# A change to a kernel

A Trainium2 kernel in Tile for eight cores. Each change is traced through the code before it is run; then its result is given, and at the end why.

## The inputs

From the reference program:

~~~python
D_MODEL = 1024
BATCH = 1
SEQ = 512
DEPTH = 1
N_BRANCH = 3
POOL_WINDOWS = (2, 4, 8, 16)
POOL_WIDTH = D_MODEL // 2
POOL_GROUP = POOL_WIDTH // len(POOL_WINDOWS)
CONV_WIDTH = D_MODEL // 2
CONV_K = 3
HEAD_DIM = 64
ATTN_GROUPS = ((128, 1), (512, 4), (2048, 16))
HEADS_PER_GROUP = 4
N_HEADS = HEADS_PER_GROUP * len(ATTN_GROUPS)
ATTN_WIDTH = N_HEADS * HEAD_DIM
ATTN_OUT = HEADS_PER_GROUP * HEAD_DIM
ATTN_BLOCK = 128
D_FF = 4 * D_MODEL
EPS = 1e-6
MASK_VALUE = -1e30
OFF_POOL = 0
OFF_CONV_B = OFF_POOL + POOL_WIDTH
OFF_CONV_C = OFF_CONV_B + CONV_WIDTH
OFF_CONV_X = OFF_CONV_C + CONV_WIDTH
OFF_Q = OFF_CONV_X + CONV_WIDTH
OFF_K = OFF_Q + ATTN_WIDTH
OFF_V = OFF_K + ATTN_WIDTH
OFF_GATE = OFF_V + ATTN_WIDTH
IN_COLS = OFF_GATE + N_BRANCH * D_MODEL
kernel_name = "hybrid_pool_conv_dilated_attn_block"
_drawn_inputs = setup_float32
def setup_float32(seed: int = 0) -> dict:
    key = jax.random.key(0)
    ks = jax.random.split(key, 17)
    L, D = DEPTH, D_MODEL
    def nrm(k, shape, fan_in):
        return jax.random.normal(k, shape, jnp.float32) * (fan_in ** -0.5)
    def gain(k, shape):
        return 1.0 + 0.02 * jax.random.normal(k, shape, jnp.float32)
    return {
        "x": jax.random.normal(ks[0], (BATCH, SEQ, D), jnp.float32),
        "norm_mix": gain(ks[1], (L, D)),
        "w_in": nrm(ks[2], (L, D, IN_COLS), D),
        "b_gate": 0.01 * jax.random.normal(ks[3], (L, N_BRANCH * D), jnp.float32),
        "pool_mix": nrm(ks[4], (L, len(POOL_WINDOWS), POOL_GROUP, POOL_GROUP), POOL_GROUP),
        "pool_scale": gain(ks[5], (L, POOL_WIDTH)),
        "conv_w": nrm(ks[6], (L, CONV_K, CONV_WIDTH), CONV_K),
        "q_gain": gain(ks[7], (L, HEAD_DIM)),
        "k_gain": gain(ks[8], (L, HEAD_DIM)),
        "w_pool_up": nrm(ks[9], (L, POOL_WIDTH, D), POOL_WIDTH),
        "w_conv_out": nrm(ks[10], (L, CONV_WIDTH, D), CONV_WIDTH),
        "w_attn_up": nrm(ks[11], (L, ATTN_OUT, D), ATTN_OUT),
        "w_o": nrm(ks[12], (L, D, D), D),
        "norm_mlp": gain(ks[13], (L, D)),
        "w_ff1": nrm(ks[14], (L, D, D_FF), D),
        "w_ff2": nrm(ks[15], (L, D_FF, D), D_FF),
    }
def setup_float32(seed=0):
    import zlib
    import numpy as np
    out = dict(_drawn_inputs(seed))
    spreads = {}
    factors = {'norm_mix': 2.752,
     'b_gate': 21.853,
     'pool_scale': 28.255,
     'q_gain': 30.061,
     'k_gain': 30.652,
     'norm_mlp': 12.317}
    for name, (base, spread) in spreads.items():
        noise = np.random.default_rng([zlib.crc32(name.encode()), seed]).standard_normal(out[name].shape)
        drawn = base * np.exp(spread * noise) if base else spread * noise
        out[name] = __import__('jax').numpy.asarray(drawn.astype(out[name].dtype))
    for name, factor in factors.items():
        out[name] = (out[name] * factor).astype(out[name].dtype)
    return out
def setup_inputs():
    return {k: jnp.asarray(v).astype(jnp.bfloat16) for k, v in setup_float32(0).items()}
~~~

## The kernel

This version passes the check below.

~~~python
import ml_dtypes
import numpy as np
import concourse.bass as bass
from concourse import mybir
BF = mybir.dt.bfloat16
F32 = mybir.dt.float32
F16 = mybir.dt.float16
ALU = mybir.AluOpType
AF = mybir.ActivationFunctionType
AX = mybir.AxisListType
ET = mybir.EngineType
GROUPS = [list(range(8))]
ALL = ("core_a", "core_b", "hbm")
NEG = -1e30
EPS = 1e-6
def input_shard_spec():
    return {
        "x": (None, ALL, None),
        "conv_w": (None, None, ALL),
        "w_pool_up": (None, None, ALL),
        "w_conv_out": (None, None, ALL),
        "w_attn_up": (None, None, ALL),
        "w_o": (None, None, ALL),
        "w_ff1": (None, None, ALL),
        "w_ff2": (None, None, ALL),
    }
def _constants():
    bf = ml_dtypes.bfloat16
    ident = np.eye(128, dtype=np.float32)
    l = np.arange(128)
    dl = l[:, None] - l[None, :]
    def m0(drho):
        rel = 4 * dl + drho
        return np.where((rel >= 0) & (rel <= 128), 0.0, NEG)
    m1 = np.where(dl >= 0, 0.0, NEG)
    m2 = np.where((dl >= 0) & (dl % 4 == 0), 0.0, NEG)
    tab = np.stack([m0(1), m0(0), m0(-1), m1, m2], 1)
    band = np.zeros((4, 128, 288), np.float32)
    for g in range(4):
        w = 2 ** (g + 1)
        s = np.arange(128)[:, None]
        t = np.arange(144)[None, :]
        inw = (t - s >= 0) & (t - s < w)
        first = inw / np.minimum(t + 1, w)
        rest = inw / w
        d = (t == s) * 1.0
        band[g, :, :144] = first - d
        band[g, :, 144:] = rest - d
    return ident.astype(bf), tab.reshape(128, 640).astype(bf), band.astype(bf)
def kernel(tc, ins, outs):
    nc = tc.nc
    out = outs[0]
    c_id, c_msk, c_band = (nc.inline_tensor(a, name=f"const{i}") for i, a in enumerate(_constants()))
    with (
        tc.sbuf_pool(name="w", bufs=1) as wp,
        tc.sbuf_pool(name="work", bufs=2) as sp,
        tc.psum_pool(name="mm", bufs=4) as pm,
        tc.psum_pool(name="tp", bufs=2) as pt,
        tc.psum_pool(name="sc", bufs=1) as ps,
    ):
        manual = tc.manual_schedule(engines={ET.PE, ET.Activation, ET.DVE, ET.Pool, ET.SP})
        manual.__enter__()
        ident = wp.tile([128, 128], BF, name="ident")
        xo = wp.tile([64, 1024], BF, name="xo")
        nc.sync.dma_start(out=xo[:], in_=ins["x"][0])
        vnm = wp.tile([8, 128], BF, name="vnm")
        nc.sync.dma_start(out=ident[:], in_=c_id[:, :])
        nc.gpsimd.dma_start(out=vnm[:], in_=ins["norm_mix"][0].rearrange("(a p) -> a p", p=128))
        wiq = ins["w_in"][0].rearrange("(a p) n -> p a n", p=128)
        wq = wp.tile([128, 8, 9, 64], BF, name="wq")
        pid_a = nc.scalar.partition_id()
        for g in range(3):
            nc.scalar.dma_start(out=wq[:, :, g, :], in_=wiq[:, :, bass.ds(2816 + g * 256 + (pid_a // 2) * 64, 64)])
        pid = nc.sync.partition_id()
        warm = wp.tile([128, 512], BF, name="warm")
        nc.vector.memset(warm[:], 0.0)
        epst = wp.tile([128, 1], F32, name="epst")
        nc.vector.memset(epst[:], EPS / 4096)
        onesb = wp.tile([128, 128], BF, name="onesb")
        nc.vector.memset(onesb[:], 1.0)
        oneh = wp.tile([1, 1], F16, name="oneh")
        nc.vector.memset(oneh[:], 1.0)
        scr = wp.tile([128, 1], F32, name="scr")
        nc.scalar.activation(scr[:], epst[:], AF.Sqrt)
        j = pid // 2
        par = pid % 2
        wcb = wp.tile([128, 8, 2, 64], BF, name="wcb")
        wxp = wp.tile([128, 8, 2, 64], BF, name="wxp")
        def head(base, g, slot):
            off = base + g * 256 + j * 64
            nc.sync.dma_start(out=wq[:, :, slot, :], in_=wiq[:, :, bass.ds(off, 64)])
        tab = wp.tile([128, 5, 128], BF, name="tab")
        msk = wp.tile([128, 2, 6, 128], BF, name="msk")
        band = wp.tile([128, 288], BF, name="band")
        wg = wp.tile([128, 3, 8, 128], BF, name="wg")
        mix = wp.tile([128, 4, 128], BF, name="mix")
        pup = wp.tile([128, 4, 128], BF, name="pup")
        wpc = wp.tile([128, 8, 128], BF, name="wpc")
        wat = wp.tile([128, 4, 128], BF, name="wat")
        wo = wp.tile([128, 8, 128], BF, name="wo")
        def gate_load(e):
            nc.sync.dma_start(out=wg[:, e], in_=wiq[:, :, bass.ds(4352 + e * 1024 + pid * 128, 128)])
        vec = wp.tile([32, 128], BF, name="vec")
        nc.gpsimd.memset(vec[:], 0.0)
        for row, v in ((26, "q_gain"), (27, "k_gain")):
            nc.sync.dma_start(out=vec[row : row + 1].rearrange("o (h f) -> o h f", h=2), in_=ins[v][:, :].unsqueeze(1).to_broadcast([1, 2, 64]))
        nc.sync.dma_start(out=vec[16:20, :], in_=ins["pool_scale"][0].rearrange("(a p) -> a p", p=128))
        nc.sync.dma_start(out=vec[23:26, 0:64], in_=ins["conv_w"][0])
        nmlp = ins["norm_mlp"][0].rearrange("(a p) -> a p", p=128)
        nc.sync.dma_start(out=vec[8:9, :], in_=nmlp[bass.ds(pid, 1), :])
        bg = ins["b_gate"][0].rearrange("(e n) -> e n", e=3)
        nc.sync.dma_start(out=vec[20:23, :], in_=bg[:, bass.ds(pid * 128, 128)])
        pid_v = nc.vector.partition_id()
        par_v = pid_v % 2
        ident2 = wp.tile([128, 128], BF, name="ident2")
        ue = wp.tile([64, 6, 128], BF, name="ue")
        nc.vector.memset(ue[:, 0:2, 0:1], 0.0)
        w1 = [wp.tile([128, 8, 256], BF, name=f"w1{h}") for h in range(2)]
        w1s = ins["w_ff1"][0].rearrange("(a p) n -> p a n", p=128)
        w2 = [wp.tile([128, 8, 2, 128], BF, name=f"w2{h}") for h in range(2)]
        w2s = ins["w_ff2"][0].rearrange("(r h p a) n -> h p r (a n)", r=8, h=2, a=2)
        def late(dst, src, mark):
            nc.gpsimd.memset(mark, 0.0)
            nc.sync.dma_start(out=dst, in_=src)
        hn = [wp.tile([128, 8, 4, 64], BF, name=f"hn{h}") for h in range(2)]
        rxa = wp.tile([128, 8, 64], F16, name="rxa")
        rsd = wp.tile([128, 8, 64], BF, name="rsd")
        pcs = wp.tile([128, 2, 2, 128], BF, name="pcs")
        pca = [wp.tile([128, 8, 256], BF, name=f"pca{r}") for r in range(2)]
        ys = [wp.tile([128, 128], BF, name=f"ys{r}") for r in range(2)]
        ya = [wp.tile([128, 8, 128], BF, name=f"ya{r}") for r in range(2)]
        ms = [wp.tile([128, 256], BF, name=f"ms{r}") for r in range(2)]
        ma = [wp.tile([128, 8, 256], BF, name=f"ma{r}") for r in range(2)]
        x1s = [wp.tile([128, 256], BF, name=f"x1s{r}") for r in range(2)]
        x1g = [wp.tile([128, 256], BF, name=f"x1g{r}") for r in range(2)]
        x1a = [wp.tile([128, 8, 256], BF, name=f"x1a{r}") for r in range(2)]
        sss = [wp.tile([128, 2], F32, name=f"sss{r}") for r in range(2)]
        ssa = [wp.tile([128, 8, 2], F32, name=f"ssa{r}") for r in range(2)]
        hid = [[wp.tile([128, 256], BF, name=f"hid{r}{m}") for m in range(4)] for r in range(2)]
        hida = [[wp.tile([128, 8, 256], BF, name=f"hida{r}{m}") for m in range(4)] for r in range(2)]
        fin = [wp.tile([128, 128], BF, name=f"fin{t}") for t in range(4)]
        fo = [wp.tile([128, 8, 128], BF, name=f"fo{t}") for t in range(4)]
        x1t = [wp.tile([128, 2, 128], BF, name=f"x1t{r}") for r in range(2)]
        shared = [*hn, rxa, rsd, *pca, *ya, *ma, *x1a, *ssa, *sum(hida, []), *fo]
        with tc.collective(replica_groups=GROUPS, shared_outs=[t[:] for t in shared], sems=31) as cc:
            sems = iter(cc.sems)
            def send(dst, src, **kw):
                s = next(sems)
                n = cc.remote_dma_broadcast_einops(dst, src, remote_sem=s, **kw)
                cc.wait_inc(s, n, acquire=[dst])
            AG = dict(repeat="R p f -> S p R f")
            mm = nc.tensor.matmul
            wps0 = pm.tile([128, 512], F32, name="wps0", tag="mm")
            def keep_warm(n, cols=256):
                for i in range(n):
                    mm(wps0[:, 0:cols], lhsT=warm[:, 0:128], rhs=warm[:, 0:cols], start=True, stop=True, skip_group_check=True)
            keep_warm(5, 512)
            tpa = pt.tile([128, 8, 64], BF, name="tpa", tag="tp")
            for k in range(8):
                nc.tensor.transpose(tpa[:, k, :], xo[:, 128 * k : 128 * k + 128], ident[0:64, 0:64])
            vnp = pm.tile([128, 8], BF, name="vnp", tag="mm")
            nc.tensor.transpose(vnp[:], vnm[:], ident[0:8, 0:8])
            gmix = wp.tile([128, 8], F32, name="gmix")
            nc.vector.tensor_copy(gmix[:], vnp[:])
            tpb = pt.tile([128, 8, 64], BF, name="tpb", tag="tp")
            for k in range(8):
                nc.tensor.transpose(tpb[:, k, :], xo[:, 128 * k : 128 * k + 128], ident[0:64, 0:64])
            xg = [wp.tile([128, 4, 64], BF, name=f"xg{h}") for h in range(2)]
            for h in range(2):
                nc.vector.tensor_tensor(xg[h][:].rearrange("p k (q l) -> p k q l", q=4), tpa[:, 4 * h : 4 * h + 4].rearrange("p k (l q) -> p k q l", q=4), gmix[:, 4 * h : 4 * h + 4].unsqueeze(2).unsqueeze(3).to_broadcast([128, 4, 4, 16]), ALU.mult)
                send(hn[h][:].rearrange("p R a b -> p R (a b)"), xg[h][:].rearrange("p a b -> p (a b)"), **AG)
            sqT = wp.tile([128, 8, 64], BF, name="sqT")
            nc.scalar.activation(sqT[:].rearrange("p k (q l) -> p k q l", q=4), tpb[:].rearrange("p k (l q) -> p k q l", q=4), AF.Square)
            ssp = pm.tile([128, 64], F32, name="ssp", tag="mm")
            for k in range(8):
                mm(ssp[:], lhsT=onesb[:], rhs=sqT[:, k], start=k == 0, stop=k == 7)
            rt = wp.tile([128, 64], F32, name="rt")
            nc.scalar.activation(rt[:], ssp[:], AF.Sqrt, bias=epst[:], scale=1.0 / (1024 * 4096))
            rxs = wp.tile([128, 64], F16, name="rxs")
            with nc.allow_low_precision(reason="11-bit row scales"):
                nc.vector.reciprocal(rxs[:], rt[:])
            send(rxa[:], rxs[:], **AG)
            xraw = wp.tile([128, 8, 64], BF, name="xraw")
            nc.scalar.copy(xraw[:].rearrange("p k (q l) -> p k q l", q=4), tpb[:].rearrange("p k (l q) -> p k q l", q=4))
            nc.vector.tensor_scalar(ident2[:], ident[:], 2.0, None, ALU.mult)
            keep_warm(3, 512)
            def cols(base, dst):
                nc.sync.dma_start(out=dst, in_=wiq[:, :, bass.ds(base + pid * 64, 64)])
            nc.gpsimd.memset(wxp[0:1, 0, 0, 0:1], 0.0)
            cols(1536, wxp[:, :, 0, :])
            cols(0, wxp[:, :, 1, :])
            for g in range(3):
                head(2048, g, 3 + g)
            nc.sync.dma_start(out=tab[:], in_=c_msk[:, :].rearrange("p (a b) -> p a b", a=5))
            nc.sync.dma_start(out=band[:], in_=c_band[bass.ds(j, 1)].rearrange("o p f -> (o p) f"))
            cols(1024, wcb[:, :, 0, :])
            cols(512, wcb[:, :, 1, :])
            for g in range(3):
                head(3584, g, 6 + g)
            gate_load(2)
            nc.sync.dma_start(out=mix[:], in_=ins["pool_mix"][0].rearrange("g c d -> c g d"))
            nc.sync.dma_start(out=pup[:], in_=ins["w_pool_up"][0].rearrange("(g p) n -> p g n", p=128))
            gate_load(0)
            nc.sync.dma_start(out=wat[0:64], in_=ins["w_attn_up"][0].rearrange("(a p) n -> p a n", p=64))
            nc.sync.dma_start(out=wpc[64:128], in_=ins["w_conv_out"][0].rearrange("(a p) n -> p a n", p=64))
            gate_load(1)
            pid_g = nc.gpsimd.partition_id()
            par_g = pid_g % 2
            for r in range(2):
                nc.gpsimd.tensor_copy(msk[:, r, 0:2], tab[:, 1 - r : 3 - r])
                nc.gpsimd.tensor_copy(msk[:, r, 2:4], tab[:, bass.ds(2 - 2 * par_g, 1)].to_broadcast([128, 2, 128]))
                nc.gpsimd.tensor_copy(msk[:, r, 4:6], tab[:, 3:5])
            hT = [wp.tile([128, 8, 2, 128], BF, name=f"hT{r}") for r in range(2)]
            for h in range(2):
                for q in range(2):
                    for r in range(2):
                        off = ((par_v if q == 0 else 1 - par_v) * 2 + r) * 16
                        nc.vector.tensor_copy(
                            hT[r][:, 4 * h : 4 * h + 4, q].rearrange("p k (R l) -> p k R l", l=16),
                            hn[h][:, :, :, bass.ds(off, 16)].rearrange("p R k l -> p k R l"),
                        )
            ebo = wp.tile([128, 4], F32, name="ebo")
            rxo = wp.tile([128, 4], F32, name="rxo")
            rxb = wp.tile([128, 512], F16, name="rxb")
            def own(r, k, q):
                return hT[r][:, k, q, :]
            vv = wp.tile([128, 2, 3, 2, 64], BF, name="vv")
            vo = wp.tile([128, 2, 2, 64], BF, name="vo")
            ss_t, rn_t = {}, {}
            def rms_sum(key, src, n):
                sq = sp.tile([128, n, 64], F32, name=f"qsq{n}")
                nc.scalar.activation(sq[:], src, AF.Square)
                ss = ss_t[key] = wp.tile([128, n], F32, name=f"ss{key}")
                nc.vector.tensor_reduce(ss[:], sq[:], AX.X, ALU.add)
            def rms_root(key, bias):
                ss = ss_t[key]
                for lo, hi, b in bias:
                    nc.scalar.activation(ss[:, lo:hi], ss[:, lo:hi], AF.Sqrt, bias=ebo[:, b : b + 1], scale=1.0 / 64)
            def rms_scale(key, dst, src, n):
                rn = wp.tile([128, n], F32, name=f"rn{key}")
                nc.vector.reciprocal(rn[:], ss_t[key][:])
                nc.vector.tensor_tensor(dst, src, rn[:].unsqueeze(2).to_broadcast([128, n, 64]), ALU.mult)
            nk = [wp.tile([128, 3, 64], BF, name=f"nk{r}") for r in range(2)]
            nq = [wp.tile([128, 3, 64], BF, name=f"nq{r}") for r in range(2)]
            no = wp.tile([128, 2, 64], BF, name="no")
            kall = wp.tile([128, 6, 128], BF, name="kall")
            qall = [wp.tile([128, 2, 128], BF, name=f"qall{r}") for r in range(2)]
            qk = [pm.tile([128, 3, 64], F32, name="qk", tag="mm") for r in range(2)]
            qo = pm.tile([128, 2, 64], F32, name="qo", tag="mm")
            for h in range(2):
                for r in range(2):
                    for k in range(4 * h, 4 * h + 4):
                        mm(qk[r][:], lhsT=own(r, k, 0), rhs=wq[:, k, 0:3, :], start=k == 0, stop=k == 7)
                for r in range(2):
                    for k in range(4 * h, 4 * h + 4):
                        mm(qo[:, r], lhsT=own(r, k, 1), rhs=wq[:, k, 0, :], start=k == 0 and r == 0, stop=k == 7, skip_group_check=True)
            nc.vector.tensor_copy(rxb[:].rearrange("c (q R l) -> c q R l", q=4, R=8), rxa[:].rearrange("c R (q l) -> c q R l", q=4))
            rms_sum("k0", qk[0][:], 3)
            rxt = pt.tile([128, 4], F32, name="rxt", tag="tp")
            for q in range(4):
                mm(rxt[:, q : q + 1], lhsT=rxb[0:1, 128 * q : 128 * q + 128], rhs=oneh[:], start=q == 0, stop=q == 3, skip_group_check=True)
            rms_sum("k1", qk[1][:], 3)
            vps = pt.tile([128, 32], BF, name="vps", tag="tp")
            nc.tensor.transpose(vps[:], vec[:], ident[0:32, 0:32])
            vt = wp.tile([128, 32], F32, name="vt")
            nc.vector.tensor_copy(vt[:], vps[:])
            gain = wp.tile([128, 1], F32, name="gain")
            nc.vector.scalar_tensor_tensor(gain[:], vt[:, 26:27], 0.125, vt[:, 27:28], ALU.mult, ALU.mult)
            for q in range(2):
                off = (par_v if q == 0 else 1 - par_v) * 2
                nc.vector.tensor_scalar(rxo[:, 2 * q : 2 * q + 2], rxt[:, bass.ds(off, 2)], 1.0 / 64, None, ALU.mult)
            ri = wp.tile([128, 4], F32, name="ri")
            nc.vector.reciprocal(ri[:], rxo[:])
            nc.vector.scalar_tensor_tensor(ebo[:], ri[:], EPS, ri[:], ALU.mult, ALU.mult)
            rms_sum("o", qo[:], 2)
            rms_root("k0", [(0, 3, 0)])
            rms_root("k1", [(0, 3, 1)])
            rms_root("o", [(0, 1, 2), (1, 2, 3)])
            rms_scale("k0", nk[0][:], qk[0][:], 3)
            rms_scale("k1", nk[1][:], qk[1][:], 3)
            rms_scale("o", no[:], qo[:], 2)
            def hk(k):
                return hn[k // 4][:, :, k % 4, :]
            def zmm(t, w, ks):
                for k in ks:
                    mm(t[:], lhsT=w(k), rhs=hk(k).rearrange("c R (q l) -> c q R l", q=4), start=k == 0, stop=k == 7)
            def nat(ap):
                return ap.rearrange("c (l p r) -> c r p l", p=2, r=2)
            def res(ap):
                return ap.rearrange("c (q l) -> c q l", q=4)
            def flat(ap):
                return ap.rearrange("p a b -> p (a b)")
            wx = lambda k: flat(wxp[:, k])
            wc = lambda k: flat(wcb[:, k])
            def turnq(r, copy):
                tq = pt.tile([128, 2, 128], BF, name="tq", tag="tp")
                nc.tensor.transpose(tq[:, 0], flat(nq[r][:, 0:2]), ident[:])
                nc.tensor.transpose(tq[:, 1], flat(nq[r][:, 1:3]), ident[:])
                copy(qall[r][:, 0], tq[:, 0])
                copy(qall[r][64:128, 1], tq[64:128, 1])
            pr, den, pT = {}, {}, {}
            def scores_mm(r):
                s = ps.tile([128, 1024], F32, name="s")
                mm(s[:, 0:512], lhsT=qall[r][0:64, 0, :], rhs=flat(kall[0:64, 0:4]), start=True, stop=True, skip_group_check=True)
                mm(s[:, 512:640], lhsT=qall[r][64:128, 0, :], rhs=kall[64:128, r, :], start=True, stop=False, skip_group_check=True)
                mm(s[:, 640:768], lhsT=qall[r][64:128, 1, :], rhs=kall[64:128, 4 + r, :], start=False, stop=True, skip_group_check=True)
                return s
            def softmax(r, s):
                nm = sp.tile([128, 1], F32, name="nm")
                sn = sp.tile([128, 768], F32, name="sn")
                nc.vector.tensor_tensor_reduce(
                    out=sn[:], in0=s[:, 0:768], in1=flat(msk[:, r]), scale=-1.0, scalar=3e38, op0=ALU.add, op1=ALU.min, accum_out=nm[:]
                )
                pr[r] = sp.tile([128, 768], BF, name="pr")
                den[r] = sp.tile([128, 1], F32, name="den")
                nc.scalar.activation(pr[r][:], sn[:], AF.Exp, bias=nm[:], scale=-1.0, accum_out=den[r][:])
            pn = {}
            def scale(r):
                rd = sp.tile([128, 1], F32, name="rd")
                nc.vector.reciprocal(rd[:], den[r][:])
                pn[r] = sp.tile([128, 768], BF, name="pn")
                nc.vector.tensor_scalar(pn[r][:], pr[r][:], rd[:], None, ALU.mult)
            def turn(r):
                tpp = pt.tile([128, 6, 128], BF, name="tpp", tag="tp")
                for i in range(6):
                    nc.tensor.transpose(tpp[:, i, :], pn[r][:, 128 * i : 128 * i + 128], ident[:])
                pT[r] = sp.tile([128, 6, 128], BF, name="pT")
                nc.scalar.copy(pT[r][:], tpp[:])
            def weigh(r):
                yp = pm.tile([128, 128], F32, name="yp", tag="mm")
                vs = [vv[:, 0, 0], vv[:, 1, 0], vo[:, 0], vo[:, 1], vv[:, r, 1], vv[:, r, 2]]
                for i in range(6):
                    mm(yp[:], lhsT=flat(vs[i]), rhs=pT[r][:, i, :], start=i == 0, stop=i == 5)
                nc.scalar.copy(ys[r][:], yp[:])
                send(ya[r][:], ys[r][:], **AG)
            zxp = pm.tile([128, 512], F32, name="z", tag="mm")
            zmm(zxp, wx, range(8))
            up = wp.tile([64, 512], BF, name="up")
            nc.vector.scalar_tensor_tensor(up[:].rearrange("c (l q) -> c q l", q=4), res(zxp[64:128]), 1.0 / 64, res(rxb[64:128]), ALU.mult, ALU.mult)
            xs = wp.tile([64, 512], BF, name="xs")
            nc.vector.scalar_tensor_tensor(xs[:], zxp[0:64], 1.0 / 64, rxb[0:64], ALU.mult, ALU.mult)
            qq = [pm.tile([128, 3, 64], F32, name="qq", tag="mm") for r in range(2)]
            def queries(r):
                for k in range(8):
                    mm(qq[r][:], lhsT=own(r, k, 0), rhs=wq[:, k, 3:6, :], start=k == 0, stop=k == 7)
            queries(0)
            tk = pt.tile([128, 6, 128], BF, name="tk", tag="tp")
            for r in range(2):
                nc.tensor.transpose(tk[:, r], flat(nk[r][:, 0:2]), ident[:])
                nc.tensor.transpose(tk[:, 4 + r], flat(nk[r][:, 1:3]), ident[:])
                nc.tensor.transpose(tk[0:64, 2 + r], no[:, r], ident[:])
            tu = pt.tile([128, 4, 64], BF, name="tu", tag="tp")
            for i in range(4):
                nc.tensor.transpose(tu[:, i, :], up[:, 128 * i : 128 * i + 128], ident[0:64, 0:64])
            queries(1)
            rms_sum("q0", qq[0][:], 3)
            nc.vector.tensor_scalar(kall[:, 0:2], tk[:, 0:2], gain[:], None, ALU.mult)
            rms_root("q0", [(0, 3, 0)])
            rms_scale("q0", nq[0][:], qq[0][:], 3)
            ut = wp.tile([128, 4, 64], BF, name="ut")
            nc.scalar.copy(ut[:], tu[:])
            rms_sum("q1", qq[1][:], 3)
            rms_root("q1", [(0, 3, 1)])
            nc.vector.tensor_scalar(kall[0:64, 2:4], tk[0:64, 2:4], gain[0:64], None, ALU.mult)
            nc.vector.tensor_scalar(kall[64:128, 4:6], tk[64:128, 4:6], gain[64:128], None, ALU.mult)
            rms_scale("q1", nq[1][:], qq[1][:], 3)
            nc.scalar.activation(scr[:], epst[:], AF.Exp)
            zcb = pm.tile([128, 512], F32, name="z", tag="mm")
            zmm(zcb, wc, range(0, 3))
            turnq(0, nc.vector.tensor_copy)
            pd = pm.tile([64, 512], F32, name="pd", tag="mm")
            for i in range(4):
                n = 144 if i < 3 else 128
                bo = 0 if i == 0 else 144
                mm(
                    pd[:, 128 * i : 128 * i + n], lhsT=ut[:, i, :], rhs=band[:, bo : bo + n],
                    start=i == 0, stop=i == 3, skip_group_check=True,
                )
            zmm(zcb, wc, range(3, 5))
            turnq(1, nc.scalar.copy)
            softmax(0, scores_mm(0))
            nc.scalar.copy(pcs[0:64], nat(pd[:]))
            zmm(zcb, wc, range(5, 8))
            cbn = wp.tile([128, 512], BF, name="cbn")
            nc.vector.scalar_tensor_tensor(cbn[:], zcb[:], 1.0 / 64, rxb[:], ALU.mult, ALU.mult)
            nc.vector.tensor_tensor(flat(ue[:, 2:6]), cbn[0:64], xs[:], ALU.mult)
            nc.vector.tensor_copy(ue[:, 0:2, 1:128], ue[:, 4:6, 0:127])
            def values(r):
                b = pm.tile([128, 3, 64], F32, name="qv", tag="mm")
                for k in range(8):
                    mm(b[:], lhsT=own(r, k, 0), rhs=wq[:, k, 6:9, :], start=k == 0, stop=k == 7)
                nc.scalar.activation(vv[:, r], b[:].unsqueeze(2).to_broadcast([128, 3, 2, 64]), AF.Copy, scale=rxo[:, r : r + 1])
            values(0)
            scale(0)
            s1 = scores_mm(1)
            values(1)
            turn(0)
            o = pm.tile([128, 2, 64], F32, name="qvo", tag="mm")
            for r in range(2):
                for k in range(8):
                    mm(o[:, r], lhsT=own(r, k, 1), rhs=wq[:, k, 6, :], start=k == 0 and r == 0, stop=k == 7 and r == 1, skip_group_check=True)
            for r in range(2):
                nc.scalar.activation(vo[:, r], o[:, r].unsqueeze(1).to_broadcast([128, 2, 64]), AF.Copy, scale=rxo[:, 2 + r : 3 + r])
            cv = wp.tile([64, 3, 4, 128], BF, name="cv")
            for i in range(3):
                nc.vector.tensor_scalar(cv[:, i], ue[:, i : i + 4], vt[0:64, 23 + i : 24 + i], None, ALU.mult)
            nc.vector.tensor_tensor(cv[:, 1], cv[:, 1], cv[:, 0], ALU.add)
            nc.vector.tensor_tensor(cv[:, 2], cv[:, 2], cv[:, 1], ALU.add)
            nc.vector.tensor_tensor(
                pcs[64:128].rearrange("c r p l -> c p r l"), cv[:, 2].rearrange("c (p r) l -> c p r l", p=2),
                cbn[64:128].rearrange("c (p r l) -> c p r l", p=2, r=2), ALU.mult,
            )
            tm = pt.tile([128, 4, 128], BF, name="tm", tag="tp")
            for g in range(4):
                nc.tensor.transpose(tm[:, g, :], mix[:, g, :], ident[:])
            mT = wp.tile([128, 4, 128], BF, name="mT")
            nc.scalar.copy(mT[:], tm[:])
            softmax(1, s1)
            send(rsd[:], xraw[:], rearrange="R p S f -> S p R f")
            nc.gpsimd.tensor_copy(wat[64:128], wat[0:64])
            pus = wp.tile([128, 4, 128], BF, name="pus")
            nc.gpsimd.tensor_tensor(pus[:], pup[:], vt[:, 16:20].unsqueeze(2).to_broadcast([128, 4, 128]), ALU.mult)
            bgh = wp.tile([128, 3], F32, name="bgh")
            nc.vector.tensor_scalar(bgh[:], vt[:, 20:23], 0.5, None, ALU.mult)
            ghalf = wp.tile([128, 1], F32, name="ghalf")
            nc.vector.tensor_scalar(ghalf[:], vt[:, 8:9], 0.5, None, ALU.mult)
            tg = {}
            def gate(r, e):
                z = pm.tile([128, 256], F32, name="zg", tag="mm")
                for k in range(8):
                    mm(z[:], lhsT=wg[:, e, k], rhs=hk(k).rearrange("c R (p r l) -> c r p R l", p=2, r=2)[:, r], start=k == 0, stop=k == 7)
                zn = sp.tile([128, 256], F32, name="zn")
                nc.vector.scalar_tensor_tensor(
                    zn[:].rearrange("c (p l) -> c p l", p=2), z[:].rearrange("c (p l) -> c p l", p=2), 1.0 / 64,
                    rxb[:].rearrange("c (p r l) -> c r p l", p=2, r=2)[:, r], ALU.mult, ALU.mult,
                )
                tg[r, e] = sp.tile([128, 256], BF, name=f"tg{e}")
                nc.scalar.activation(tg[r, e][:], zn[:], AF.Tanh, bias=bgh[:, e : e + 1], scale=0.5)
            def spread_pc(r):
                send(pca[r][:], pcs[:, r].rearrange("c p l -> c (p l)"), **AG)
            spread_pc(0)
            gate(0, 2)
            scale(1)
            weigh(0)
            spread_pc(1)
            late(wo[:], ins["w_o"][0].rearrange("(a p) n -> p a n", p=128), wo[0:1, 0, 0:1])
            gate(0, 0)
            for h in range(2):
                wps = pm.tile([64, 4, 128], F32, name="wps", tag="mm")
                for i in range(4):
                    R = 4 * h + i
                    mm(
                        wps[:, i, :], lhsT=mT[:, R // 2, 64 * (R % 2) : 64 * (R % 2) + 64], rhs=pus[:, R // 2, :], start=i == 0, stop=i == 3, skip_group_check=True
                    )
                nc.scalar.copy(wpc[0:64, 4 * h : 4 * h + 4], wps[:])
            gate(0, 1)
            def branches(r):
                za = [pm.tile([128, 128], F32, name="za", tag="mm") for p in range(2)]
                for i in range(4):
                    for p in range(2):
                        mm(za[p][:], lhsT=wat[64 * p : 64 * p + 64, i, :], rhs=ya[r][64 * p : 64 * p + 64, 2 * i + p, :], start=i == 0, stop=i == 3)
                mat = []
                for p in range(2):
                    mat.append(sp.tile([128, 128], BF, name=f"mat{p}"))
                    nc.vector.scalar_tensor_tensor(mat[p][:], tg[r, 2][:, 128 * p : 128 * p + 128], 1.0, za[p][:], ALU.add, ALU.mult)
                for p in range(2):
                    c = slice(128 * p, 128 * p + 128)
                    zp = pm.tile([128, 128], F32, name="zp", tag="mm")
                    zc = pm.tile([128, 128], F32, name="zc", tag="mm")
                    for R in range(8):
                        mm(zp[:], lhsT=wpc[0:64, R, :], rhs=pca[r][0:64, R, c], start=R == 0, stop=R == 7)
                        mm(zc[:], lhsT=wpc[64:128, R, :], rhs=pca[r][64:128, R, c], start=R == 0, stop=R == 7)
                    mp = sp.tile([128, 128], BF, name="mp")
                    mc = sp.tile([128, 128], BF, name="mc")
                    mpa = sp.tile([128, 128], BF, name="mpa")
                    nc.vector.scalar_tensor_tensor(mp[:], tg[r, 0][:, c], 1.0, zp[:], ALU.add, ALU.mult)
                    nc.vector.tensor_tensor(mpa[:], mp[:], mat[p][:], ALU.add)
                    nc.vector.scalar_tensor_tensor(mc[:], tg[r, 1][:, c], 1.0, zc[:], ALU.add, ALU.mult)
                    nc.vector.tensor_tensor(ms[r][:, c], mc[:], mpa[:], ALU.add)
                    send(ma[r][:, :, c], ms[r][:, c], **AG)
            def late_w2(h):
                late(w2[h][:].rearrange("p r a n -> p r (a n)"), w2s[h], w2[h][0:1, 0, 0, 0:1])
            zo_t = {}
            def residual(r):
                zo_t[r] = [pt.tile([128, 128], F32, name="zo", tag="tp")[:] for p in range(2)]
                for p in range(2):
                    mm(zo_t[r][p], lhsT=ident2[:], rhs=rsd[:].rearrange("c R (q l) -> c q R l", q=4)[:, 2 * p + r], start=True, stop=False, skip_group_check=True)
            def outproj(r):
                for p in range(2):
                    c = slice(128 * p, 128 * p + 128)
                    zo = zo_t[r][p]
                    for R in range(8):
                        mm(zo, lhsT=wo[:, R, :], rhs=ma[r][:, R, c], start=False, stop=R == 7, skip_group_check=True)
                    nc.scalar.activation(x1g[r][:, c], zo, AF.Copy, scale=ghalf[:])
                    send(x1a[r][:, :, c], x1g[r][:, c], **AG)
                    nc.vector.tensor_scalar(x1s[r][:, c], zo, 0.5, None, ALU.mult)
            sqx = wp.tile([128, 512], BF, name="sqx")
            def squares(r):
                nc.vector.tensor_tensor(sqx[:, 256 * r : 256 * r + 256], x1s[r][:], x1s[r][:], ALU.mult)
            def owncols(r):
                tx = pt.tile([128, 2, 128], BF, name="tx", tag="tp")
                for p in range(2):
                    nc.tensor.transpose(tx[:, p, :], x1s[r][:, 128 * p : 128 * p + 128], ident[:])
                nc.scalar.copy(x1t[r][:], tx[:])
            branches(0)
            late(w1[0][:], w1s[:, :, 0:256], w1[0][0:1, 0, 0:1])
            turn(1)
            gate(1, 2)
            weigh(1)
            late(w1[1][:], w1s[:, :, 256:512], w1[1][0:1, 0, 0:1])
            gate(1, 0)
            gate(1, 1)
            residual(0)
            outproj(0)
            late_w2(0)
            branches(1)
            late_w2(1)
            squares(0)
            owncols(0)
            r2 = wp.tile([128, 4], F32, name="r2")
            def ff1(r, m):
                f = pm.tile([128, 256], F32, name="f", tag="mm")
                for R in range(8):
                    mm(f[:], lhsT=w1[m // 2][:, R, m % 2 :: 2], rhs=x1a[r][:, R, :], start=R == 0, stop=R == 7)
                rl = sp.tile([128, 256], BF, name="rl")
                nc.scalar.activation(rl[:], f[:], AF.Relu)
                nc.vector.tensor_tensor(hid[r][m][:], rl[:], rl[:], ALU.mult)
            def spread(r, m):
                send(hida[r][m][:], hid[r][m][:], **AG)
            def rowsums(r):
                pss = pt.tile([128, 2], F32, name="pss", tag="tp")
                for p in range(2):
                    c = 256 * r + 128 * p
                    mm(pss[:, p : p + 1], lhsT=sqx[:, c : c + 128], rhs=onesb[:, 0:1], start=p == 0, stop=p == 1, skip_group_check=True)
                nc.vector.tensor_copy(sss[r][:], pss[:])
                send(ssa[r][:], sss[r][:], **AG)
            def rowscale(r):
                ssr = wp.tile([128, 2], F32, name=f"ssr{r}")
                nc.vector.tensor_reduce(ssr[:], ssa[r][:].rearrange("p a b -> p b a"), AX.X, ALU.add)
                nc.vector.tensor_scalar(ssr[:], ssr[:], 1.0 / 1024, EPS, ALU.mult, ALU.add)
                nc.vector.reciprocal(r2[:, 2 * r : 2 * r + 2], ssr[:])
            def ff2(t, n=1):
                r, p = t // 2, t % 2
                w = 128 // n
                for h in range(n):
                    c = slice(w * h, w * h + w)
                    f2 = pm.tile([128, w], F32, name="f2", tag="mm")
                    for m in range(4):
                        for R in range(8):
                            mm(f2[:], lhsT=hida[r][m][:, R, 128 * p : 128 * p + 128], rhs=w2[m // 2][:, R, m % 2, c], start=m + R == 0, stop=m + R == 10)
                    nc.vector.scalar_tensor_tensor(fin[t][:, c], f2[:], r2[:, t : t + 1], x1t[r][:, p, c], ALU.mult, ALU.add)
                    send(fo[t][:, :, c], fin[t][:, c], **AG)
            def store(t, eng=nc.sync):
                r, p = t // 2, t % 2
                orow = out[0].rearrange("(l rho) d -> rho l d", rho=4)[2 * p + r]
                eng.dma_start(out=orow, in_=fo[t][:].rearrange("p a b -> p (a b)"))
            ff1(0, 0)
            spread(0, 0)
            rowsums(0)
            residual(1)
            ff1(0, 1)
            ff1(0, 2)
            outproj(1)
            spread(0, 1)
            squares(1)
            spread(0, 2)
            ff1(0, 3)
            spread(0, 3)
            rowscale(0)
            owncols(1)
            rowsums(1)
            for m in range(4):
                ff1(1, m)
                spread(1, m)
            rowscale(1)
            ff2(0)
            ff2(1)
            store(0)
            ff2(2)
            store(1)
            ff2(3, 2)
            store(2, nc.gpsimd)
            store(3)
        manual.__exit__(None, None, None)
~~~

## The check

Each version is built for the chip and then run in the instruction-level simulator with its race detector on. The run must end, and the outputs must be finite and agree with the reference within bounds. A version can fail by a data race, a semaphore race, a deadlock, NaN or inf, wrong values, a read of memory that it has not written, or a refusal by the build. The simulator fills memory that was never written with NaN and refuses most reads of bytes that still belong to an earlier tile. Tile gives a tile its slot at its first write; tiles of one tag take their slots in the order in which the code first writes them, while other ready work may be reordered; a deadlock over slots is found when the kernel is built.

## Change 1, to the kernel above

~~~diff
--- before.py
+++ after.py
@@ -2,6 +2,7 @@
 import numpy as np
 import concourse.bass as bass
 from concourse import mybir
+from concourse.replica_groups import PhysicalAddress, get_dma_mask_from_physical, logical_to_physical_core_id
 BF = mybir.dt.bfloat16
 F32 = mybir.dt.float32
 F16 = mybir.dt.float16
@@ -517,6 +518,17 @@
             late_w2(1)
             squares(0)
             owncols(0)
+            def gather(dst, src):
+                sem = next(sems)
+                for arm in tc.SwitchCoreId([ET.Pool], n=128):
+                    base = arm.logical - arm.logical % 8
+                    rank = arm.logical - base
+                    phys = [logical_to_physical_core_id(base + r, arm.node_id_4) for r in range(8)]
+                    pa = PhysicalAddress.from_phys(phys[0], node_id=arm.node_id_4)
+                    masks = [get_dma_mask_from_physical(p, phys[0]) for p in phys]
+                    cc.remote_dma(dst[:, rank, :], src, remote_sem=sem, pid=pa.pnc, routing_id=pa.rid, dma_engine_mask=masks[rank])
+                    if rank == 0:
+                        cc.wait_inc(sem, sum(bin(m).count("1") for m in masks), acquire=[dst])
             r2 = wp.tile([128, 4], F32, name="r2")
             def ff1(r, m):
                 f = pm.tile([128, 256], F32, name="f", tag="mm")
@@ -549,7 +561,7 @@
                         for R in range(8):
                             mm(f2[:], lhsT=hida[r][m][:, R, 128 * p : 128 * p + 128], rhs=w2[m // 2][:, R, m % 2, c], start=m + R == 0, stop=m + R == 10)
                     nc.vector.scalar_tensor_tensor(fin[t][:, c], f2[:], r2[:, t : t + 1], x1t[r][:, p, c], ALU.mult, ALU.add)
-                    send(fo[t][:, :, c], fin[t][:, c], **AG)
+                gather(fo[t][:], fin[t][:])
             def store(t, eng=nc.sync):
                 r, p = t // 2, t % 2
                 orow = out[0].rearrange("(l rho) d -> rho l d", rho=4)[2 * p + r]
~~~

### Trace

1. The diff, hunk by hunk.
- Import: adds `PhysicalAddress`, `get_dma_mask_from_physical` and `logical_to_physical_core_id`. No buffer is touched.
- After `owncols(0)`: defines `gather(dst, src)`. It takes one name from `sems`, opens `tc.SwitchCoreId([ET.Pool], n=128)`, issues one `cc.remote_dma` per arm into `dst[:, rank, :]`, and issues `cc.wait_inc` only under `if rank == 0`.
- In `ff2`: removes `send(fo[t][:, :, c], fin[t][:, c], **AG)` from the `h` loop and puts `gather(fo[t][:], fin[t][:])` after that loop. It touches `fin[t]`, `fo[t]` and the semaphore order. No pool tag and no PSUM bank changes.

2. Names and the semaphore supply. `sems=31` gives an iterator that the passing code must not exhaust. Its sends are: `hn` 2, `rxa` 1, `rsd` 1, `ya` 2, `pca` 2, `ma` 4, `x1a` 4, `ssa` 2, `hida` 8, and `fo` 1+1+1+2 = 5. The sum is 31. After the change `fo` takes 4, one per `ff2` call, so the sum is 30. `next(sems)` never runs dry, and one semaphore stays unused. Each gather has its own semaphore, so no two gathers in flight share a count. That suspicion closes on `sem = next(sems)`, which stands outside the arm loop: all arms of one gather name the same semaphore.

3. Shapes and indices. `fo[t]` is [128, 8, 128] BF, 2048 bytes per partition. `dst[:, rank, :]` is [128, 128], and `src` is `fin[t][:]`, also [128, 128]. Rank 0 writes bytes 0 to 255 of each partition, rank 3 writes 768 to 1023, and rank 7 writes 1792 to 2047. The eight slices are disjoint and fill the tile, so on the receiver no two writers meet.

4. Is `fin[t]` whole when it is sent? For `ff2(0)`, `n=1`, `w=128`, and one `scalar_tensor_tensor` fills all 128 columns. For `ff2(3, 2)`, `w=64`: trip `h=0` writes 0 to 63 and trip `h=1` writes 64 to 127. The `gather` line is indented at the level of `for h`, so it runs after both trips and names the whole tile. Its read depends on both writes. This closes.

5. The arms, by hand. For logical core 0, `base` is 0 and `rank` is 0; for 3, `base` 0 and `rank` 3; for 7, `rank` 7; for 127, `base` 120 and `rank` 7. In every arm `pa` is built from `phys[0]`, so the destination core is always the first core of the block of eight. The arm for `rank` 0 also sends, to its own address. No arm targets `phys[1]` to `phys[7]`.

6. The count waited for. The receiver waits for `sum(bin(m).count("1") for m in masks)`, where `masks` has one entry per rank with `phys[0]` as the second argument. Each sender uses `masks[rank]`. If every engine in a mask contributes one increment, the sum over eight senders equals the wait. The Trainium skill's DMA page says that each participating engine posts a +1 write landing after its data and that only the full count means that everything landed; it does not define these mask helpers. On the printed arithmetic the wait on rank 0 asks for all eight shares, and no rank waits for something nobody sends. No deadlock shows here.

7. Who reads `fo[t]`? `store(t)` ends in `eng.dma_start(out=orow, in_=fo[t][:].rearrange("p a b -> p (a b)"))`. It stands under no core condition and was not edited. Calls `store(0)`, `store(1)`, `store(2, nc.gpsimd)` and `store(3)` therefore run on all eight cores, each reading all 2048 bytes per partition of its own `fo[t]`.

8. Who writes `fo[t]` on core 3? Before the change, the `AG` broadcast from each core wrote its own slice R on every core, and `cc.wait_inc` on every core acquired it. After it, step 5 gives `phys[0]` as the only destination. Searching the other lines: `fo` appears in its allocation, in `shared`, in the gather and in `store`. `fo = [wp.tile(...)]` is in a pool with `bufs=1` under separate names `fo0` to `fo3`, so it does not inherit another tile's slot. Not even core 3's own slice is copied locally: its `remote_dma` goes to rank 0. On ranks 1 to 7 the four `fo` tiles are never written.

9. Does something hold the store back there? In those arms there is no `wait_inc`, so nothing blocks; the store proceeds. It copies whatever `fo[t]` holds. Under the stated check, memory never written is filled with NaN, so each of those cores' four stores writes NaN. With `orow` taking rho = `2 * p + r`, t=0 gives rho 0, t=1 gives 2, t=2 gives 1 and t=3 gives 3. All 512 rows of `out` on seven cores are affected.

10. Rank 0 itself. Its `fo[t]` is filled by eight slices, acquired by `wait_inc` on Pool, and stored afterwards through the `acquire=[dst]` dependency. `store(2)` issues from Pool, the same engine as the waits, and the others from SP. Rank 0 would hold the full, finite result. So the fault appears only if outputs of other ranks are judged; the printed lines give no output shard spec and no line that restricts the output to rank 0, and the passing kernel made all eight complete.

11. Weighing. Build legality of the 128-arm switch on Pool cannot be settled from these lines, and the Trainium skill does not say. The one fault that holds on every schedule is the unconditional store of tiles that no writer reaches on ranks 1 to 7. The expected first sign is NaN in the outputs of those cores, with a reported unwritten read as the neighbouring form. A pass remains possible only if rank 0's output alone is compared.

Verdict before the run: it produces NaN or inf (chance of passing: 27 in 100).

### Result

The version read memory that it had not written, or went out of bounds.

~~~text
concourse.bass_interp.WorkerFailure: Worker process crashed during simulation: 2 (exit code 1), 4 (exit code 1), 5 (exit code 1), 6 (exit code 1), 7 (exit code 1), 8 (exit code 1)
Worker 2 raised RuntimeError: Attempt to read data for sbuf tensor fo0_208 (id: 78) accessed memory that's uninitialized
(The other workers' errors are in this exception's `raised`, and on stderr.)
~~~

## Why change 1 failed

Another version passed the same check. Against the failing version:

~~~diff
--- before.py
+++ after.py
@@ -142,6 +142,8 @@
         fin = [wp.tile([128, 128], BF, name=f"fin{t}") for t in range(4)]
         fo = [wp.tile([128, 8, 128], BF, name=f"fo{t}") for t in range(4)]
         x1t = [wp.tile([128, 2, 128], BF, name=f"x1t{r}") for r in range(2)]
+        for t in range(4):
+            nc.vector.memset(fo[t][:], 0.0)
         shared = [*hn, rxa, rsd, *pca, *ya, *ma, *x1a, *ssa, *sum(hida, []), *fo]
         with tc.collective(replica_groups=GROUPS, shared_outs=[t[:] for t in shared], sems=31) as cc:
             sems = iter(cc.sems)
~~~

In `gather`, every arm builds its target from `phys[0]`, so all eight slices of `fo[t]` land on the first core of the block. `store(t)` stands under no core condition and still reads the whole of `fo[t]` on every core, through `in_=fo[t][:].rearrange("p a b -> p (a b)")`. On ranks 1 to 7 nothing has written those bytes. `store(0)` comes first in the code, and the message names `fo0_208` as uninitialized. Six workers are listed (2, 4, 5, 6, 7, 8), so the pair on each of them is likely this store and the missing writer.

The wait is no help there. `cc.wait_inc` stands only under `if rank == 0`; the join pads the other arms to its count, so the store proceeds without data.

In the passing kernel `send(fo[t][:, :, c], fin[t][:, c], **AG)` broadcast every slice to every core.

The repair's `nc.vector.memset(fo[t][:], 0.0)` gives each `fo[t]` defined bytes. It silences the check: those ranks now store zeros, and rank 0 receives the gather as before. That this version passes shows that zeros there are accepted. On a chip (not run), the failing version would store leftover bytes on those ranks and rank 0's rows would be complete, so by the code only the checker objects.

The trace in hindsight. The cause was right, the form was not: steps 7 and 8 decided it, but the run stopped at the read.
Step 9, "each of those cores' four stores writes NaN": the simulator refused the read of `fo0`, so no store finished. Its "no `wait_inc`, so nothing blocks" is false too: after the join the store waits for the largest arm's count, which padding meets.
Step 10, "the fault appears only if outputs of other ranks are judged", and step 11, "A pass remains possible only if rank 0's output alone is compared", are false: the refused read ends the run whichever outputs are compared.
Step 10, "on Pool, the same engine as the waits": `cc.wait_inc` executes nothing; `acquire=[dst]` holds the store.
Step 11's doubt about the build is settled: it built. The passing version settles that ranks 1 to 7 need not hold the result.

To carry over. When a broadcast to all cores becomes a gather to one, list every read of the destination tile that still runs on the other cores, and find who writes it there; a simulator that refuses unwritten reads stops at that read before any NaN reaches an output.
